# A change to a kernel

A Trainium2 kernel in raw Bass for eight cores. Each change is traced through the code before it is run; then its result is given, and at the end why.

## The inputs

From the reference program:

~~~python
D_MODEL = 1024
BATCH = 8
SEQ = 2048
DEPTH = 1
N_ATTN_HEADS = 8
HEAD_DIM = 64
D_ATTN = N_ATTN_HEADS * HEAD_DIM
D_POOL = D_MODEL - D_ATTN
POOL_WINDOWS = (2, 4, 8, 16)
N_POOL_GROUPS = len(POOL_WINDOWS)
POOL_GROUP_DIM = D_POOL // N_POOL_GROUPS
D_MIX = D_ATTN + D_POOL
D_IN_PROJ = 3 * D_ATTN + D_POOL
MOBA_BLOCK = 256
MOBA_TOPK = 3
Q_CHUNK = 128
ROPE_THETA = 10000.0
D_FF = ((8 * D_MODEL // 3 + 127) // 128) * 128
CONV_WIDTH = 3
RMS_EPS = 1e-6
NEG_INF = -1e30
kernel_name = "hybrid_moba_pool_convffn_layer"
def setup_inputs(seed: int = 0) -> dict:
    key = jax.random.key(seed)
    ks = jax.random.split(key, 16)
    f32 = jnp.float32
    def nrm(k, shape, scale):
        return jax.random.normal(k, shape, f32) * scale
    return {
        "x": nrm(ks[0], (BATCH, SEQ, D_MODEL), 1.0),
        "norm_mix_pre": 1.0 + nrm(ks[1], (DEPTH, D_MODEL), 0.05),
        "w_in": nrm(ks[2], (DEPTH, D_MODEL, D_IN_PROJ), D_MODEL ** -0.5),
        "w_pool": nrm(ks[3], (DEPTH, N_POOL_GROUPS, POOL_GROUP_DIM, POOL_GROUP_DIM), POOL_GROUP_DIM ** -0.5),
        "b_pool": nrm(ks[4], (DEPTH, D_POOL), 0.01),
        "pool_scale": 1.0 + nrm(ks[5], (DEPTH, D_POOL), 0.1),
        "w_out": nrm(ks[6], (DEPTH, D_MIX, D_MODEL), D_MIX ** -0.5),
        "norm_mix_post": 1.0 + nrm(ks[7], (DEPTH, D_MODEL), 0.05),
        "norm_ffn_pre": 1.0 + nrm(ks[8], (DEPTH, D_MODEL), 0.05),
        "w_up": nrm(ks[9], (DEPTH, D_MODEL, 2 * D_FF), D_MODEL ** -0.5),
        "conv_w": nrm(ks[10], (DEPTH, CONV_WIDTH, 1, 2 * D_FF), CONV_WIDTH ** -0.5),
        "conv_b": nrm(ks[11], (DEPTH, 2 * D_FF), 0.01),
        "w_down": nrm(ks[12], (DEPTH, D_FF, D_MODEL), D_FF ** -0.5),
        "norm_ffn_post": 1.0 + nrm(ks[13], (DEPTH, D_MODEL), 0.05),
    }
~~~

## The kernel

This version passes the check below. Parts that the changes do not touch are left out, as marked.

~~~python
import heapq
import numpy as np
from contextlib import ExitStack
import concourse.bass as bass
import concourse.mybir as mybir
from concourse.bass_utils import run_bass_kernel_spmd
from concourse.alu_op_type import AluOpType as ALU
F32 = mybir.dt.float32
BF16 = mybir.dt.bfloat16
AF = mybir.ActivationFunctionType
AX = mybir.AxisListType
S = 2048
D = 1024
NT = 16
NG = 4
H = 8
DH = 64
DFF = 2816
NPAIR = 22
NEG = -30000.0
EPS = 1e-6
SCALE = DH ** -0.5
COMPUTE = ("pe", "act", "dve", "pool")
P_ATT, P_PREP, P_SEC1, P_FFN = 0, 1000000, 2000000, 3000000
class Buf:
    def __init__(self, excl=False):
        self.w = []
        self.r = []
        self.pw = []
        self.excl = excl
        self.use = None
    def rd(self):
        return self.w + self.r if self.excl else list(self.w)
    def wr_new(self):
        deps = self.r + self.w
        self.pw = deps
        self.w = []
        self.r = []
        return list(deps)
    def wr_more(self):
        return list(self.pw)
    def all(self):
        return self.r + self.w
class Use:
    def __init__(self, cands):
        self.cands = cands
        self.ids = None
        self.ops = []
        self.left = 0
        self.b = [Buf(excl=True) for _ in cands[0]]
        for b in self.b:
            b.use = self
class Sched:
    LAT = {("act", "pe"): 0.145, ("dve", "pe"): 0.145, ("pool", "pe"): 0.145, ("pe", "act"): 0.3, ("pe", "dve"): 0.272,
# ... lines 55 to 57 left out
    SLACK = {"pool": 0.4}
    RATE = 320000.0
    CAST = 215000.0
    def __init__(self, nc, st):
        self.nc = nc
        self.st = st
        self.streams = {e: [] for e in COMPUTE + ("sp",)}
        self.sems = {e: st.enter_context(nc.semaphore("s_" + e)) for e in COMPUTE}
        self.dsem = {}
        self.ops = []
        self.order = 0
        self.base = 0
    def _collect(self, eng, rd, wr, wp, deps):
        ds = list(deps)
        for b in rd:
            ds += b.rd()
        for b in wr:
            ds += b.wr_new()
        for b in wp:
            ds += b.wr_more()
            if eng == "pe":
                ds += [h for h in b.w if "pe" in h["alts"]]
        return ds
    def _add(self, o, raw, rd, wr, wp, prio=None):
        seen = set()
        o["raw"] = [d for d in raw if id(d) not in seen and not seen.add(id(d))]
# ... lines 84 to 98 left out
    def cost(eng, n, kind):
# ... lines 100 to 122 left out
        return 0.06, 0.06
    def op(self, eng, fn, rd=(), wr=(), wp=(), deps=(), n=512, kind=None, slack=None):
        raw = self._collect(eng, rd, wr, wp, deps)
        alts = {eng: (fn,) + self.cost(eng, n, kind)}
        o = dict(kind="op", sig=False, seq=0, alts=alts, slack=0.15 if slack is None else slack)
        return self._add(o, raw, rd, wr, wp)
    def either(self, fns, n, kinds=None, **kw):
        o = self.op("act", None, n=n, **kw)
        o["alts"] = {e: (fns[e],) + self.cost(e, n, (kinds or {}).get(e)) for e in fns}
        return o
    def dma(self, queue, key, pairs, rd=(), wr=(), wp=(), deps=(), nbytes=524288, cast=False, prio=None):
        raw = self._collect(queue, rd, wr, wp, deps)
        if key not in self.dsem:
            self.dsem[key] = [self.st.enter_context(self.nc.semaphore("d_" + key)), 0]
        fn = lambda e: [e.dma_start(out=o_, in_=i_) for (o_, i_) in pairs]
        o = dict(kind="dma", key=key, sig=False, seq=0, slack=0.0, ndma=len(pairs), nbytes=nbytes, cast=cast,
                 alts={queue: (fn, (0.62 if queue == "pool" else 0.45) * len(pairs), 0.0)})
        return self._add(o, raw, rd, wr, wp, prio)
    def schedule(self):
# ... lines 142 to 167 left out
        while done < len(ops):
            best = None
            for e in self.streams:
                while avail[e] and "t0" in avail[e][0][2]:
                    heapq.heappop(avail[e])
                while wait[e] and "t0" in wait[e][0][3]:
                    heapq.heappop(wait[e])
                if avail[e]:
# ... lines 176 to 183 left out
            t, _, e = best
            while wait[e] and wait[e][0][0] <= t + 1e-9:
                c = heapq.heappop(wait[e])
                heapq.heappush(avail[e], c[1:])
# ... lines 188 to 255 left out
    def emit(self, block):
        self.schedule()
        for e, s in self.streams.items():
            for o in s:
                best = {}
                o["deps"] = []
                for d in o["raw"]:
                    if d["kind"] == "dma":
                        o["deps"].append(d)
                    elif not (d["eng"] == "pe" and e == "pe"):
                        if d["eng"] not in best or best[d["eng"]]["pos"] < d["pos"]:
                            best[d["eng"]] = d
                for d in best.values():
                    d["sig"] = True
                    o["deps"].append(d)
        keyq = {}
        for e, s in self.streams.items():
            n = 0
            for o in s:
                if o["kind"] == "dma":
                    assert keyq.setdefault(o["key"], e) == e, "dma key used from two queues"
                    self.dsem[o["key"]][1] += 16 * o["ndma"]
                    o["seq"] = self.dsem[o["key"]][1]
                    o["sem"] = self.dsem[o["key"]][0]
                elif o["sig"]:
                    n += 1
                    o["seq"] = n
                    o["sem"] = self.sems[e]
        def make(eng):
            def body(e):
                waited = {}
                for o in self.streams[eng]:
                    need = {}
                    for d in o["deps"]:
                        k = "d_" + d["key"] if d["kind"] == "dma" else d["eng"]
                        if k not in need or need[k][1] < d["seq"]:
                            need[k] = (d["sem"], d["seq"])
                    for k, (sem, val) in need.items():
                        if waited.get(k, 0) < val:
                            e.wait_ge(sem, val)
                            waited[k] = val
                    ins = o["fn"](e)
                    if o["kind"] == "dma":
                        for i in ins:
                            i.then_inc(o["sem"], 16)
                    elif o["sig"]:
                        ins.then_inc(o["sem"], 1)
            return body
        block.sync(make("sp"))
        block.gpsimd(make("pool"))
        block.scalar(make("act"))
        block.vector(make("dve"))
        block.tensor(make("pe"))
LAST = {}
def build():
    nc = bass.Bass("TRN2", target_bir_lowering=False)
    def din(name, shape):
        return nc.dram_tensor(name, list(shape), F32, kind="ExternalInput").ap()
# ... lines 314 to 329 left out
    out_d = nc.dram_tensor("out", [S, D], F32, kind="ExternalOutput").ap()
    x1_d = nc.dram_tensor("x1s", [S, D], F32, kind="Internal").ap()
    with ExitStack() as st:
        MEM = st.enter_context(nc.sbuf_tensor("MEM", [128, 53184], F32))
        top = [0]
        def carve(n):
            a = top[0]
            top[0] += n
            assert top[0] <= 53184, top[0]
            return a
        def f32v(a, n):
            return MEM[:, a:a + n]
        def b16v(a, n):
            return MEM[:, a:a + n].bitcast(BF16)
# ... lines 344 to 349 left out
        n1a = [f32v(aWIN + 6144 + i * 1024, 1024) for i in range(2)]
        n1b = [f32v(aWIN + 6144 + i * 1024, 1024) for i in range(2)]
        KT = [b16v(aKT + i * 2048, 2048).rearrange("p (h n) -> p h n", h=8) for i in range(4)]
        wst = [f32v(a, 2048).rearrange("p (c n) -> p c n", c=8) for a in (aKT + 2048, aKT + 4096, aKT + 6144, aQT + 2048, aXS, aXS + 2048)]
        QT = [b16v(aQT + i * 2048, 2048).rearrange("p (h n) -> p h n", h=8) for i in range(2)]
        gbuf = [b16v(aST + i * 512 if i < 3 else (aKT + (i - 3) * 512 if i < 19 else aQT + 2048 + (i - 19) * 512), 512)
                for i in range(NPAIR)]
        VA = b16v(aVA, 4224).rearrange("p (t h n) -> p t h n", t=NT, h=H)
        yb = [b16v(aVA + 5184 + i * 256, 256).rearrange("p (q n) -> p q n", q=4) for i in range(2)]
        wd = [b16v(aVA + c * 512 if c < 12 else aWIN + (c - 12) * 512, 512) for c in range(NPAIR)]
        HY = b16v(aHY, 8192).rearrange("p (c n) -> p c n", c=8)
        xs = [f32v(aXS + i * 1024, 1024) for i in range(4)]
        xn = [b16v(a, 512) for a in (aXN, aXN + 512, aPT, aPT + 512)]
        rpt = [f32v(aRP + i * 1024, 1024).rearrange("p (a n) -> p a n", a=2) for i in range(2)]
        rtmp = [f32v(aRP + 2048 + i * 512, 512) for i in range(4)]
        tA = [f32v(aRP + i * 1024, 1024) for i in range(4)]
        stg = [[b16v(aST + i * 512 + s * 256, 256) for s in range(2)] for i in range(3)]
        g_fpost = f32v(aGP, 1024)
        poolA = b16v(aPL, 768).rearrange("p (a g n) -> p a g n", a=3, g=4)
        wpool = b16v(aPL + 768, 256).rearrange("p (g n) -> p g n", g=4)
        uring = b16v(aPL + 1024, 1280).rearrange("p (t n) -> p t n", t=5)
        diffs = [b16v(aPL + 2304 + i * 256, 256) for i in range(2)]
        PT = [b16v(aPT + i * 256, 256) for i in range(8)]
# ... lines 373 to 376 left out
        sm = f32v(carve(160), 160)
        sq = [sm[:, 16 * i:16 * i + 16] for i in range(3)]
        rs = [sm[:, 48 + 16 * i:64 + 16 * i] for i in range(3)]
        rv = [sm[:, 96 + 16 * i:112 + 16 * i] for i in range(3)]
        mhalf = sm[:, 144:145]
        pbs = sm[:, 148:152]
        aMK = carve(192)
# ... lines 384 to 392 left out
        MBT = MEM[0:64, aGM:aGM + 256].bitcast(BF16)
        aT8 = carve(256)
        top8 = f32v(aT8, 256).rearrange("p (a j) -> p a j", j=8)
        MB = b16v(carve(128), 128)
        aCW, aHL = aT8, aMK
        cwb = f32v(aCW, 176).rearrange("p (c k) -> p c k", c=44)
        halo = f32v(aHL, 88).rearrange("p (c k) -> p c k", c=44)
        corr = f32v(aHL + 88, 88).rearrange("p (c k) -> p c k", c=44)
        PS = [st.enter_context(nc.psum_tensor("ps%d" % i, [128, 1024], F32)) for i in range(4)]
        bk = [PS[i // 2][:, (i % 2) * 512:(i % 2) * 512 + 512] for i in range(8)]
        bkh = [b.bitcast(BF16) for b in bk]
        ALL8 = [(i,) for i in range(8)]
        HI4 = [(i,) for i in range(4, 8)]
        QKB, PVB = [(0,), (1,)], [(2,), (3,)]
        HIP = [(4, 5), (6, 7)]
        ALLP = [(2 * i, 2 * i + 1) for i in range(4)]
        rest = [ALL8]
        block = st.enter_context(nc.Block())
        sc = Sched(nc, st)
        op, dma = sc.op, sc.dma
        B = {}
        def buf(name):
            if name not in B:
                B[name] = Buf()
            return B[name]
        def W(first, b):
            return dict(wr=[b]) if first else dict(wp=[b])
        sc.base = P_PREP
        cstf = f32v(aT8, 256)
        op("pool", lambda e: e.memset(mhalf, -0.5), wr=[buf("mhalf")], n=1, kind="set")
        op("act", lambda e: e.activation(out=sm[:, 145:146], in_=mhalf, func=AF.Exp), rd=[buf("mhalf")], wr=[buf("tl")], n=1)
        def zero_rows(a, name, deps=()):
            op("dve", lambda e: e.memset(MEM[64:72, a:a + 2048], 0.0), wr=[buf(name)], deps=deps, n=1650)
# ... lines 426 to 428 left out
        def va_ones(half, deps=()):
            op("dve", lambda e: e.memset(MEM[:, aVA + 2112 * half:aVA + 2112 * half + 2112].rearrange(
                "p (a n) -> p a n", n=33)[:, :, 32:33], ones), wr=[buf("VAones%d" % half)], deps=deps, n=64)
        va_ones(0)
        op("dve", lambda e: e.memset(kmD, 0.0), wr=[buf("kmD")], n=128)
        def load_x(tt, deps=()):
            s = tt % 4
            dma("sp", "fx%d" % s, [(xs[s], x_d[tt * 128:(tt + 1) * 128, :])], wr=[buf("xs%d" % s)], deps=deps)
        def load_rope(G, deps=()):
            s = G % 2
            dma("sp", "rp%d" % s, [(rpt[s], rope_d[G])], wr=[buf("rp%d" % s)], deps=deps)
        xsrc = {}
        for tt in range(NT):
            xsrc[tt] = (xs[tt % 4], buf("xs%d" % (tt % 4)))
        for i in range(3):
            xsrc[4 + i] = (f32v(aVA + 2112 + 1024 * i, 1024), buf("x%d" % (4 + i)))
        xsrc[7] = (f32v(aGP, 1024), buf("x7"))
        def first_x(tt, deps=()):
            return dma("sp", "xf%d" % tt, [(xsrc[tt][0], x_d[tt * 128:(tt + 1) * 128, :])], wr=[xsrc[tt][1]], deps=deps)
        WCH = [("qk", i) for i in (0, 2, 1, 3)] + [("vu", i) for i in range(4)]
        wslot = [0, 1, 2, 3, 4, 5, 0, 1]
        wst_al = {}
        def load_w(n):
            kind, i = WCH[n]
            src = w_qk_d[i] if kind == "qk" else w_vu_d[i]
            k = wslot[n]
            dma("sp", "ws%d" % k, [(wst[k], src)], wr=[buf("ws%d" % k)], deps=wst_al.get(n, ()), nbytes=1048576)
        def cast_w(n):
            kind, i = WCH[n]
            st_, sb = wst[wslot[n]], buf("ws%d" % wslot[n])
            for c in range(8):
                dst = wqk[i][:, c, :] if kind == "qk" else wvu[i // 2][:, c, (i % 2) * 256:(i % 2) * 256 + 256]
                db = buf("wqk%d" % i) if kind == "qk" else buf("wvu%d" % i)
                first = c == 0
                sc.either(dict(
                    dve=lambda e, c=c, dst=dst: e.tensor_scalar(out=dst, in0=st_[:, c, :], scalar1=gcol[:, c:c + 1],
                                                                scalar2=None, op0=ALU.mult),
                    act=lambda e, c=c, dst=dst: e.activation(out=dst, in_=st_[:, c, :], func=AF.Copy,
                                                             scale=gcol[:, c:c + 1])),
                    256, dict(dve="x2", act="sb"), rd=[sb, buf("gcol")], **W(first, db))
        for tt in range(4):
            first_x(tt)
            if tt == 0:
                dma("sp", "cst", [(cstf, idtri_d.rearrange("p a n -> p (a n)"))], wr=[buf("top8")], nbytes=131072)
        op("dve", lambda e: e.tensor_copy(out=MEM[:, aCS:aCS + 128].bitcast(BF16), in_=cstf), rd=[buf("top8")], wr=[buf("cst")],
           n=256)
        dma("sp", "c0", [(gcol, gcol_d)], wr=[buf("gcol")], nbytes=4096)
        load_w(0)
        load_w(1)
        dma("sp", "rp0", [(rpt[0], rope_d[0])], wr=[buf("rp0")])
        dma("sp", "c1", [(colp, colp_d), (hm, hm_d)], wr=[buf("c1")], nbytes=8000)
        for n in range(2, 4):
            load_w(n)
        def rsqrt(i, tt):
            v, y, s = rv[i][:, tt:tt + 1], rs[i][:, tt:tt + 1], sq[i][:, tt:tt + 1]
            op("pool", lambda e: e.tensor_scalar(out=v, in0=s, scalar1=1.0 / D, scalar2=EPS, op0=ALU.mult, op1=ALU.add),
               rd=[buf("sq%d_%d" % (i, tt))], wr=[buf("rv%d_%d" % (i, tt))], kind="one")
            op("pool", lambda e: e.tensor_tensor(out=y, in0=v, in1=mhalf, op=ALU.pow),
               rd=[buf("rv%d_%d" % (i, tt)), buf("mhalf")], wr=[buf("rs%d_%d" % (i, tt))], kind="pow")
            return buf("rs%d_%d" % (i, tt))
        hT_b = [buf("hT%d" % t) for t in range(NT)]
        yT_b = [buf("yT%d" % g) for g in range(NG)]
        hT2_b = [buf("hT2_%d" % t) for t in range(NT)]
        VA_b = [buf("VA%d" % t) for t in range(NT)]
        nstg = [0]
        def prep_norm(tt):
            xa, xab = xsrc[tt]
            xi = tt if tt < 4 else tt % 2
            xb = buf("xn%d" % xi)
            op("act", lambda e: e.activation(out=xn[xi], in_=xa, func=AF.Square, accum_out=sq[0][:, tt:tt + 1]),
               rd=[xab], wr=[xb, buf("sq0_%d" % tt)], n=1024, kind="acc")
            rb = rsqrt(0, tt)
            sc.either(dict(
                dve=lambda e: e.tensor_scalar(out=xn[xi], in0=xa, scalar1=rs[0][:, tt:tt + 1], scalar2=None, op0=ALU.mult),
                act=lambda e: e.activation(out=xn[xi], in_=xa, func=AF.Copy, scale=rs[0][:, tt:tt + 1])),
                1024, dict(dve="x2", act="sb"), rd=[xab, rb], wr=[xb])
            return lambda: transposes(tt, xb, hT_b[tt], xi, 0.0 if tt < 4 else 0.8)
        def transposes(tt, xb, dst_b, xi, slack):
            u = Use(rest[0])
            for c in range(8):
                tr = op("pe", lambda e, c=c: e.transpose(out=bkh[u.ids[0]][:, c * 128:(c + 1) * 128],
                                                    in_=xn[xi][:, c * 128:(c + 1) * 128], identity=ident),
                   rd=[xb, buf("cst")], n=128, slack=slack, **W(c == 0, u.b[0]))
            def src():
                return bkh[u.ids[0]].rearrange("p (c n) -> p c n", c=8)
            dst = HY[:, :, tt * 128:(tt + 1) * 128]
            sc.either(dict(act=lambda e: e.copy(out=dst, in_=src()), dve=lambda e: e.tensor_copy(out=dst, in_=src())),
                      1024, dict(dve="x2"), rd=u.b, wr=[dst_b])
            return tr
        def qk_unit(G, kind, hg):
            wi = (0 if kind == "k" else 2) + hg
            bb = [Use(rest[0]), Use(rest[0])]
            for s in range(2):
                for c in range(8):
                    op("pe", lambda e, c=c, s=s: e.matmul(bk[bb[s].ids[0]], lhsT=wqk[wi][:, c, s * 128:(s + 1) * 128],
                                                          rhs=HY[:, c, G * 512:(G + 1) * 512], start=(c == 0), stop=(c == 7)),
                       rd=[buf("wqk%d" % wi)] + hT_b[4 * G:4 * G + 4], **W(c == 0, bb[s].b[0]))
            rb = buf("rp%d" % (G % 2))
            t_b = [buf("rt%d" % i) for i in range(4)]
            for i, (s, a) in enumerate(((0, 0), (0, 1), (1, 1), (1, 0))):
                op("dve", lambda e, i=i, s=s, a=a: e.tensor_tensor(out=rtmp[i], in0=bk[bb[s].ids[0]], in1=rpt[G % 2][:, a, :],
                                                                  op=ALU.mult),
                   rd=[bb[s].b[0], rb], wr=[t_b[i]])
            k_ = nstg[0] % 3
            nstg[0] += 1
            sb_ = [buf("stg%d_%d" % (k_, s)) for s in range(2)]
            op("pool", lambda e: e.tensor_tensor(out=stg[k_][0], in0=rtmp[0], in1=rtmp[2], op=ALU.subtract),
               rd=[t_b[0], t_b[2]], wr=[sb_[0]])
            op("pool", lambda e: e.tensor_tensor(out=stg[k_][1], in0=rtmp[3], in1=rtmp[1], op=ALU.add),
               rd=[t_b[1], t_b[3]], wr=[sb_[1]])
            if kind == "k":
                dst, db = KT[G], buf("KT%d_%d" % (G, hg))
                alias = buf("ws%d" % (G - 1)).all() if G else []
            else:
                dst, db = QT[G % 2], buf("QT%d_%d" % (G % 2, hg))
                alias = buf("ws3").all() if G == 1 else []
            for s in range(2):
                dma("pool" if G == 0 else "sp", "sg%d%d_%d" % (G == 0, k_, s), [(dst[32 * s:32 * s + 32, 4 * hg:4 * hg + 4, :], stg[k_][s])],
                    rd=[sb_[s]], deps=alias, nbytes=131072, **W(s == 0, db))
            if kind == "k":
                for s in range(2):
                    op("dve", lambda e, s=s: e.tensor_reduce(out=ksum[:, s, :], in_=stg[k_][s].rearrange("p (j n) -> p j n", j=2),
                                                             axis=AX.X, op=ALU.add),
                       rd=[sb_[s]], wr=[buf("ksum%d" % s)])
                    op("dve", lambda e, s=s: e.tensor_tensor(
                        out=kmD[:, hg, s, :, 2 * G:2 * G + 2], in0=ksum[:, s, :].unsqueeze(1).to_broadcast([128, 4, 2]),
                        in1=hm.unsqueeze(2).to_broadcast([128, 4, 2]), op=ALU.mult),
                       rd=[buf("ksum%d" % s), buf("c1")], wp=[buf("kmD")], n=8)
            return k_
        def gating(G, ks):
            u = Use(rest[0])
            def g_v():
                return bk[u.ids[0]][:, 0:256]
            def mT():
                return bkh[u.ids[0]][0:64, 512:1024]
# ... lines 564 to 572 left out
            def tab(a):
                return mk[:, a, 2 * G:2 * G + 2, :].unsqueeze(2).to_broadcast([128, 2, 16, 8])
            def v4(ap):
                return ap.rearrange("p (q r j) -> p q r j", q=2, r=16)
# ... lines 577 to 586 left out
            for q in range(2):
                op("dve", lambda e, q=q: e.tensor_tensor(
                    out=MB[:, q * 128:(q + 1) * 128].rearrange("p (i j h) -> p i h j", i=2, h=8),
                    in0=gm[:, q * 128:(q + 1) * 128].rearrange("p (i h j) -> p i h j", i=2, h=8),
                    in1=mk[:, 2, 2 * G + q, :].unsqueeze(1).unsqueeze(1).to_broadcast([128, 2, 8, 8]), op=ALU.add),
                   rd=[gmb, buf("mk")], n=800, **W(q == 0, buf("MB")))
            for i in range(4):
# ... lines 594 to 599 left out
        def vu1(tt, s):
            u = Use(rest[0])
            nh = 2 if tt < 4 else 1
            for hf in range(nh):
                ca, cb = (hf * 256, hf * 256 + 256) if nh == 2 else (0, 512)
                for c in range(8):
                    op("pe", lambda e, c=c, ca=ca, cb=cb: e.matmul(
                        bk[u.ids[0]][:, ca:cb], lhsT=HY[:, c, tt * 128:(tt + 1) * 128], rhs=wvu[s][:, c, ca:cb],
                        start=(c == 0), stop=(c == 7)),
                       rd=[buf("wvu%d" % (2 * s + q)) for q in range(2) if ca < 256 * q + 256 and cb > 256 * q] + [hT_b[tt]],
                       n=cb - ca, **W(hf == 0 and c == 0, u.b[0]))
            if s == 0:
                dst = VA[:, tt, :, 0:64]
                def src():
                    return bk[u.ids[0]].rearrange("p (h n) -> p h n", h=H)
                sc.either(dict(act=lambda e: e.copy(out=dst, in_=src()), dve=lambda e: e.tensor_copy(out=dst, in_=src())),
                          512, rd=u.b, wr=[VA_b[tt]])
            else:
                dst = uring[:, tt % 5, :]
                sc.either(dict(act=lambda e: e.copy(out=dst, in_=bk[u.ids[0]]),
                               dve=lambda e: e.tensor_copy(out=dst, in_=bk[u.ids[0]])),
                          512, rd=u.b, wr=[buf("ur%d" % (tt % 5))])
        op("pool", lambda e: e.tensor_tensor(out=pbs, in0=colp[:, 0:4], in1=colp[:, 4:8], op=ALU.mult), rd=[buf("c1")],
           wr=[buf("pbs")], kind="one")
        def pool_mix(G):
            for g in range(4):
                b = [Use(rest[0]), Use(rest[0])]
                for i in range(4):
                    tt = 4 * G + i
                    op("pe", lambda e, g=g, i=i, tt=tt, b=b: e.matmul(
                        bk[b[0].ids[0]][:, i * 128:(i + 1) * 128], lhsT=uring[:, tt % 5, g * 128:(g + 1) * 128],
                        rhs=poolA[:, 2 if tt == 0 else 0, g, :], start=True, stop=(tt == 0)),
                       rd=[buf("ur%d" % (tt % 5)), buf("poolc")], n=128, **W(i == 0, b[0].b[0]))
                    if tt > 0:
                        op("pe", lambda e, g=g, i=i, tt=tt, b=b: e.matmul(
                            bk[b[0].ids[0]][:, i * 128:(i + 1) * 128], lhsT=uring[:, (tt - 1) % 5, g * 128:(g + 1) * 128],
                            rhs=poolA[:, 1, g, :], start=False, stop=True),
                           rd=[buf("ur%d" % ((tt - 1) % 5)), buf("poolc")], wp=[b[0].b[0]], n=128)
                df = diffs[g % 2]
                op("act", lambda e, df=df, b=b: e.copy(out=df, in_=bk[b[0].ids[0]]), rd=[b[0].b[0]], wr=[buf("df%d" % (g % 2))])
                op("pe", lambda e, g=g, df=df, b=b: e.matmul(bk[b[1].ids[0]], lhsT=wpool[:, g, :], rhs=df, start=True, stop=True),
                   rd=[buf("df%d" % (g % 2)), buf("poolc")], wr=[b[1].b[0]])
                dst = HY[:, 4 + g, G * 512:(G + 1) * 512]
                sc.either(dict(
                    dve=lambda e, g=g, b=b, dst=dst: e.tensor_scalar(
                        out=dst, in0=bk[b[1].ids[0]], scalar1=colp[:, g:g + 1], scalar2=colp[:, 4 + g:5 + g],
                        op0=ALU.add, op1=ALU.mult),
                    act=lambda e, g=g, b=b, dst=dst: e.activation(
                        out=dst, in_=bk[b[1].ids[0]], func=AF.Identity, scale=colp[:, 4 + g:5 + g], bias=pbs[:, g:g + 1])),
                    512, dict(act="ptr", dve="ptr"), rd=[b[1].b[0], buf("c1"), buf("pbs")], wp=[yT_b[G]])
        def attn(G):
            nkt = 4 * G + 4
            its = [(h, kt) for h in range(H) for kt in range(nkt)]
            N = len(its)
            qu = [Use(QKB) for _ in its]
            pu = [Use(PVB) for _ in range(H)]
            def qk(n):
                h, kt = its[n]
                nd = kt - 4 * G
                c0 = max(0, nd) * 128
                u = qu[n]
                op("pe", lambda e: e.matmul(bk[u.ids[0]][:, c0:512], lhsT=KT[kt // 4][0:72, h, (kt % 4) * 128:(kt % 4) * 128 + 128],
                                            rhs=QT[G % 2][0:72, h, c0:512], start=True, stop=(nd < 0)),
                   rd=[buf("KT%d_%d" % (kt // 4, h // 4)), buf("QT%d_%d" % (G % 2, h // 4)),
                       buf("QTm%d" % (G % 2)), buf("KTind%d" % (kt // 4))], wr=u.b, n=512 - c0)
                if nd >= 0:
                    op("pe", lambda e: e.matmul(bk[u.ids[0]][:, c0:c0 + 128], lhsT=ident, rhs=tri, start=False, stop=True),
                       rd=[buf("cst")], wp=u.b, n=128)
            qk(0)
            qk(1)
            for n in range(N):
                h, kt = its[n]
                c0 = max(0, kt - 4 * G) * 128
                u, pb, p = qu[n], pu[h], n % 8
                op("act", lambda e, c0=c0, u=u, p=p: e.activation(out=PT[p][:, c0:512], in_=bk[u.ids[0]][:, c0:512], func=AF.Exp,
                                                                  scale=SCALE),
                   rd=u.b, wr=[buf("PT%d" % p)], n=512 - c0)
                for qb in range(c0 // 128, 4):
                    op("pe", lambda e, h=h, kt=kt, qb=qb, p=p, pb=pb: e.matmul(
                        bk[pb.ids[0]][:, qb * 65:qb * 65 + 65], lhsT=PT[p][:, qb * 128:qb * 128 + 128], rhs=VA[:, kt, h, 0:65],
                        start=(kt == 0 and qb == 0), stop=(kt == nkt - 1)),
                       rd=[buf("PT%d" % p), VA_b[kt], buf("VAones%d" % (kt // 8))], n=128, **W(kt == 0 and qb == 0, pb.b[0]))
                if n + 2 < N:
                    qk(n + 2)
                if kt == nkt - 1:
                    r, k = h % 2, (h // 2) % 2
                    rcb, ybb = buf("rec%d" % r), buf("yb%d" % k)
                    def pv(pb=pb):
                        return bk[pb.ids[0]][:, 0:260].rearrange("p (q n) -> p q n", q=4)
                    op("dve", lambda e, r=r, pv=pv: e.reciprocal(out=rec[:, r, :], in_=pv()[:, :, 64]),
                       rd=[pb.b[0]], wr=[rcb], n=4, kind="x8")
                    op("dve", lambda e, r=r, k=k, pv=pv: e.tensor_tensor(
                        out=yb[k][:, :, 64 * r:64 * r + 64], in0=pv()[:, :, 0:64],
                        in1=rec[:, r, :].unsqueeze(2).to_broadcast([128, 4, 64]), op=ALU.mult),
                       rd=[pb.b[0], rcb], n=256, **W(r == 0, ybb))
                    if r == 1:
                        tu = Use(HI4)
                        for qb in range(4):
                            op("pe", lambda e, qb=qb, k=k, tu=tu: e.transpose(
                                out=bkh[tu.ids[0]][:, qb * 128:qb * 128 + 128], in_=yb[k][:, qb, :], identity=ident),
                               rd=[ybb, buf("cst")], n=128, slack=0.3, **W(qb == 0, tu.b[0]))
                        dst = HY[:, h // 2, G * 512:(G + 1) * 512]
                        def src(tu=tu):
                            return bkh[tu.ids[0]][:, 0:512]
                        sc.either(dict(act=lambda e, dst=dst, src=src: e.copy(out=dst, in_=src()),
                                       dve=lambda e, dst=dst, src=src: e.tensor_copy(out=dst, in_=src())),
                                  512, dict(dve="x2"), rd=tu.b, wp=[yT_b[G]])
        x1w = [None] * NT
        bulk = []
        def ps(u):
            return PS[u.ids[0] // 2]
        last_sec = []
        def sec1(tt):
            G, s, u = tt // 4, tt % 4, Use(HIP if tt < 12 else ALLP)
            load_x(tt)
            for dh in range(2):
                for c in range(8):
                    mm = op("pe", lambda e, c=c, dh=dh: e.matmul(
                        ps(u)[:, dh * 512:(dh + 1) * 512], lhsT=HY[:, c, tt * 128:(tt + 1) * 128],
                        rhs=w_out_sb[:, c, dh * 512:(dh + 1) * 512], start=(c == 0), stop=(c == 7)),
                       rd=[yT_b[G], buf("w_out%d" % dh)], deps=last_sec if c == 0 else (), **W(c == 0, u.b[dh]))
            last_sec[:] = [mm]
            xb, nb, xsb = buf("xn%d" % (tt % 2)), buf("n1a%d" % (tt % 2)), buf("xs%d" % s)
            op("act", lambda e: e.activation(out=n1a[tt % 2], in_=ps(u)[:, :], func=AF.Square, accum_out=sq[1][:, tt:tt + 1]),
               rd=u.b, wr=[nb, buf("sq1_%d" % tt)], n=1024, kind="acc")
            rb = rsqrt(1, tt)
            op("dve", lambda e: e.scalar_tensor_tensor(out=n1a[tt % 2], in0=ps(u)[:, :], scalar=rs[1][:, tt:tt + 1], in1=g_post,
                                                       op0=ALU.mult, op1=ALU.mult),
               rd=u.b + [rb, buf("g12")], wr=[nb], n=1024)
            op("pool", lambda e: e.tensor_tensor(out=xs[s], in0=n1a[tt % 2], in1=xs[s], op=ALU.add),
               rd=[nb], wr=[xsb], n=1024)
            x1w[tt] = dma("sp", "x1w%d" % s, [(x1_d[tt * 128:(tt + 1) * 128, :], xs[s])], rd=[xsb])
            op("act", lambda e: e.activation(out=n1a[tt % 2], in_=xs[s], func=AF.Square, accum_out=sq[2][:, tt:tt + 1]),
               rd=[xsb], wr=[nb, buf("sq2_%d" % tt)], n=1024, kind="acc")
            rb2 = rsqrt(2, tt)
            op("dve", lambda e: e.scalar_tensor_tensor(out=xn[tt % 2], in0=xs[s], scalar=rs[2][:, tt:tt + 1], in1=g_fpre,
                                                       op0=ALU.mult, op1=ALU.mult),
               rd=[xsb, rb2, buf("g12")], wr=[xb], n=1024)
            transposes(tt, xb, hT2_b[tt], tt % 2, 1.0)
        tA_b = [buf("tA%d" % i) for i in range(4)]
        g_b = [buf("gb%d" % i) for i in range(NPAIR)]
        nwu = [0]
        wu_alias = [[] for _ in range(6)]
        def load_wu(n):
            s = n % 6
            dma("pool", "wu%d" % s, [(wu[s], w_up_d[n % NPAIR])], wr=[buf("wu%d" % s)], deps=wu_alias[s] if n < 6 else (),
                nbytes=1048576, cast=True)
        def up_section(g, alias_tA, alias_g, extra=None):
            prev = [None]
            halo_al = union(["mk"])
            unit = []
            for p in range(NPAIR):
                first = None
                n = g * NPAIR + p
                ws = n % 6
                for half in range(2):
# ... lines 756 to 759 left out
                    for c in range(8):
                        for tb in range(2):
                            mm = op("pe", lambda e, c=c, half=half, pr=pr, ws=ws, tb=tb: e.matmul(
                                bk[pr.ids[tb]], lhsT=wu[ws][:, c, half * 128:(half + 1) * 128],
                                rhs=HY[:, c, g * 1024 + tb * 512:g * 1024 + tb * 512 + 512],
                                start=(c == 0), stop=(c == 7)),
# ... lines 766 to 769 left out
                    unit = [mm]
                    pb = pr.b
                    op("act", lambda e, pr=pr, ch=ch, ts=ts: e.activation(
                        out=tA[ts], in_=ps(pr)[:, :], func=AF.Identity, scale=cwb[:, ch, 2:3], bias=cwb[:, ch, 3:4]),
                       rd=pb + [buf("cwb")], wr=[tA_b[ts]], deps=alias_tA if u < 4 else (), n=1024, kind="ptr")
                    op("dve", lambda e, pr=pr, ch=ch, ts=ts: e.scalar_tensor_tensor(
                        out=tA[ts][:, 1:1024], in0=ps(pr)[:, 0:1023], scalar=cwb[:, ch, 1:2], in1=tA[ts][:, 1:1024],
                        op0=ALU.mult, op1=ALU.add), rd=pb, wr=[tA_b[ts]], n=1024)
                    op("dve", lambda e, pr=pr, ch=ch, ts=ts: e.scalar_tensor_tensor(
                        out=tA[ts][:, 2:1024], in0=ps(pr)[:, 0:1022], scalar=cwb[:, ch, 0:1], in1=tA[ts][:, 2:1024],
                        op0=ALU.mult, op1=ALU.add), rd=pb, wr=[tA_b[ts]], n=1024)
                    if g == 0:
                        op("dve", lambda e, pr=pr, ch=ch: e.tensor_copy(out=halo[:, ch, :], in_=ps(pr)[:, 1022:1024]),
                           rd=pb, n=2, deps=halo_al, **W(ch == 0, buf("halo")))
                    else:
                        op("dve", lambda e, ch=ch, ts=ts: e.tensor_tensor(
                            out=tA[ts][:, 0:2], in0=tA[ts][:, 0:2], in1=corr[:, ch, :], op=ALU.add),
                           rd=[buf("corr")], wr=[tA_b[ts]], n=2)
                if n + 6 < 2 * NPAIR:
# ... lines 789 to 792 left out
                def fin(n=n, p=p):
                    tg, tv = (2 * n) % 4, (2 * n + 1) % 4
                    op("act", lambda e: e.activation(out=tA[tg], in_=tA[tg], func=AF.Silu), rd=[tA_b[tg]], wr=[tA_b[tg]],
                       deps=last_exp if n < 4 else (), n=1024, kind="sb")
                    op("pool", lambda e: e.tensor_tensor(out=gbuf[p], in0=tA[tg], in1=tA[tv], op=ALU.mult),
                       rd=[tA_b[tg], tA_b[tv]], wr=[g_b[p]], deps=alias_g(p) if g == 0 else (), n=1024)
                if prev[0] is not None:
                    prev[0]()
                prev[0] = fin
                if extra is not None:
                    extra(p)
            prev[0]()
        outs = []
        def last_tile(p, s):
            nb = [buf("n1b%d" % (i + 2)) for i in range(2)]
            for i in range(2):
                nb[i].r = buf("n1b%d" % i).all()
            n1, acc = n1b[1], [sq[1][:, 0:1], sq[1][:, 1:2]]
            part = rv[1][:, 0:1]
            for hf in range(2):
                cs = slice(hf * 512, hf * 512 + 512)
                op("act", lambda e, cs=cs, hf=hf: e.activation(out=n1b[0][:, cs], in_=ps(p)[:, cs], func=AF.Square,
                                                               accum_out=acc[hf]),
                   rd=[p.b[hf]], wr=[buf("sqx%d" % hf)], deps=buf("n1b0").all(), n=512, kind="acc")
                op("dve", lambda e, cs=cs: e.tensor_tensor(out=n1[:, cs], in0=ps(p)[:, cs], in1=g_fpost[:, cs], op=ALU.mult),
                   rd=[p.b[hf], buf("g3")], wr=[nb[hf]], deps=buf("n1b1").all(), n=512)
            op("pool", lambda e: e.tensor_scalar(out=part, in0=acc[0], scalar1=1.0 / D, scalar2=EPS, op0=ALU.mult, op1=ALU.add),
               rd=[buf("sqx0")], wr=[buf("part")], kind="one")
            op("pool", lambda e: e.tensor_scalar(out=rv[1][:, 1:2], in0=acc[1], scalar1=1.0 / D, scalar2=part, op0=ALU.mult,
                                                 op1=ALU.add), rd=[buf("sqx1"), buf("part")], wr=[buf("rvx")], kind="one")
            op("pool", lambda e: e.tensor_tensor(out=rs[1][:, 0:1], in0=rv[1][:, 1:2], in1=mhalf, op=ALU.pow),
               rd=[buf("rvx"), buf("mhalf")], wr=[buf("rsx")], kind="pow")
            for hf in range(2):
                cs = slice(hf * 512, hf * 512 + 512)
                fb = buf("fin%d" % hf)
                op("dve", lambda e, cs=cs: e.scalar_tensor_tensor(out=xs[s][:, cs], in0=n1[:, cs], scalar=rs[1][:, 0:1],
                                                                  in1=xs[s][:, cs], op0=ALU.mult, op1=ALU.add),
                   rd=[nb[hf], buf("rsx"), buf("xs%d" % s)], wr=[fb], n=512)
                outs.append(dma("sp", "of%d" % hf, [(out_d[(NT - 1) * 128:NT * 128, cs], xs[s][:, cs])], rd=[fb], nbytes=262144))
        def down(g):
            for i in range(8):
                tt = 8 * g + i
                p, s = Use(ALLP), tt % 4
                xsb = buf("xs%d" % s)
                dma("sp", "x%d" % s, [(xs[s], x1_d[tt * 128:(tt + 1) * 128, :])], wr=[xsb], deps=[x1w[tt]])
                order = [(dh, c) for c in range(NPAIR) for dh in range(2)] if i == 0 else \
                    [(dh, c) for dh in range(2) for c in range(NPAIR)]
                for dh, c in order:
                    op("pe", lambda e, c=c, dh=dh, i=i, p=p: e.matmul(
                        bk[p.ids[dh]], lhsT=gbuf[c][:, i * 128:(i + 1) * 128], rhs=wd[c][:, dh * 512:(dh + 1) * 512],
                        start=(c == 0), stop=(c == NPAIR - 1)),
                       rd=[g_b[c], buf("wd%d" % c)], **W(c == 0, p.b[dh]))
                if tt == NT - 1:
                    last_tile(p, s)
                    continue
                nb = buf("n1b%d" % (tt % 2))
                op("act", lambda e, p=p, tt=tt: e.activation(out=n1b[tt % 2], in_=ps(p)[:, :], func=AF.Square,
                                                             accum_out=sq[0][:, tt:tt + 1]),
                   rd=p.b, wr=[nb, buf("sq0_%d" % tt)], deps=n1_alias, n=1024, kind="acc")
                rb = rsqrt(0, tt)
                op("dve", lambda e, p=p, tt=tt: e.scalar_tensor_tensor(
                    out=n1b[tt % 2], in0=ps(p)[:, :], scalar=rs[0][:, tt:tt + 1], in1=g_fpost, op0=ALU.mult, op1=ALU.mult),
                   rd=p.b + [rb, buf("g3")], wr=[nb], n=1024)
                op("dve", lambda e, tt=tt, s=s: e.tensor_tensor(out=xs[s], in0=n1b[tt % 2], in1=xs[s], op=ALU.add),
                   rd=[nb], wr=[xsb], n=1024)
                outs.append(dma("sp", "o%d" % s, [(out_d[tt * 128:(tt + 1) * 128, :], xs[s])], rd=[xsb]))
        def union(names):
            return sum([buf(n).all() for n in names], [])
        def norms(G):
            sc.base = P_PREP
            late = [prep_norm(tt) for tt in range(4 * G, 4 * G + 4)] if G == 0 else []
            for f in late:
                f()
            for tt in range(4 * G, 4 * G + 4) if G else ():
                prep_norm(tt)()
        def qk_all(G):
            ks = []
            for kind, hg in (("k", 0), ("q", 0), ("k", 1), ("q", 1)):
                k_ = qk_unit(G, kind, hg)
                if kind == "q":
                    ks.append(k_)
            return ks
        def next_x(G):
            for tt in range(4 * G, 4 * G + 4):
                load_x(tt, bulk)
            load_rope(G, bulk)
        def vu(G, s):
            for tt in range(4 * G, 4 * G + 4):
                vu1(tt, s)
            if s == 1:
                yT_b[G].pw = sum([hT_b[4 * G + i].all() for i in range(4)], [])
        def prep(G):
            norms(G)
            ks = qk_all(G)
            gating(G, ks)
            vu(G, 0)
            vu(G, 1)
            if G < 3:
                next_x(G + 1)
            pool_mix(G)
# ... lines 893 to 899 left out
        for tt in range(4, 8):
# ... lines 901 to 929 left out
        sc.base = P_ATT
        attn(0)
        sc.base = P_PREP
# ... lines 933 to 937 left out
        sc.base = P_ATT
        attn(1)
        sc.base = P_PREP
# ... lines 941 to 945 left out
        sc.base = P_SEC1
# ... lines 947 to 955 left out
        sc.base = P_ATT
        attn(2)
        sc.base = P_SEC1
        for tt in range(8):
            sec1(tt)
        sc.base = P_ATT
# ... lines 962 to 971 left out
        sc.base = P_SEC1
        for tt in range(8, 12):
            sec1(tt)
        sc.base = P_FFN
# ... lines 976 to 981 left out
        def alias_g(p):
            return st_al if p < 3 else (k_al if p < 19 else q_al[1])
        def load_wd(c, dep=()):
            al = va_al if c < 12 else union(["w_out0", "w_out1", "g12"])
            dma("pool", "wd%d" % c, [(wd[c], w_down_v[:, c, :])], wr=[buf("wd%d" % c)], deps=al + list(dep), cast=True)
        def late(p):
            if p in (2, 4, 6, 8):
                sec1(11 + p // 2)
# ... lines 990 to 1036 left out
    cs = np.stack([np.cos(ang), np.sin(ang)], axis=0).astype(f)
    rope = np.repeat(cs.reshape(2, NG, 512, 32).transpose(1, 3, 0, 2), 4, axis=1)
    mk = np.zeros((3, 8, 8), f)
    for qb in range(8):
# ... lines 1041 to 1049 left out
    poolA = np.zeros((3, 4, 128, 128), f)
# ... lines 1051 to 1054 left out
        poolA[0, g] = band / w - (t == tp)
        poolA[1, g] = ((t + 128 - tp) < w) / w
        cnt = np.minimum(t + 1, w)
        poolA[2, g] = band / cnt - (t == tp)
    poolc = np.concatenate([poolA.transpose(2, 0, 1, 3).reshape(128, 1536),
                            np.asarray(inputs["w_pool"][0], f).transpose(1, 0, 2).reshape(128, 512)], axis=1)
# ... lines 1061 to 1068 left out
_NC_CACHE = {}
def kernel(**inputs):
    shared = host_prep(inputs)
    x = np.asarray(inputs["x"], np.float32)
    if "nc" not in _NC_CACHE:
        _NC_CACHE["nc"] = build()
    nc = _NC_CACHE["nc"]
    in_maps = [dict(shared, x=np.ascontiguousarray(x[b])) for b in range(8)]
    res = run_bass_kernel_spmd(nc, in_maps, core_ids=list(range(8)))
    return np.stack([r["out"] for r in res.results], axis=0).astype(np.float32)
~~~

## The check

Each version is built for the chip and then run in the instruction-level simulator with its race detector on. The run must end, and the outputs must be finite and agree with the reference within bounds. A version can fail by a data race, a semaphore race, a deadlock, NaN or inf, wrong values, a read of memory that it has not written, or a refusal by the build. The simulator fills memory that was never written with NaN and refuses most reads of bytes that still belong to an earlier tile.

## Change 1, to the kernel above

~~~diff
--- before.py
+++ after.py
@@ -403,7 +403,7 @@
         bkh = [b.bitcast(BF16) for b in bk]
         ALL8 = [(i,) for i in range(8)]
         HI4 = [(i,) for i in range(4, 8)]
-        QKB, PVB = [(0,), (1,)], [(2,), (3,)]
+        QKB, PVB = [(0,), (1,), (2,)], [(3,), (2,)]
         HIP = [(4, 5), (6, 7)]
         ALLP = [(2 * i, 2 * i + 1) for i in range(4)]
         rest = [ALL8]
@@ -480,11 +480,9 @@
         for n in range(2, 4):
             load_w(n)
         def rsqrt(i, tt):
-            v, y, s = rv[i][:, tt:tt + 1], rs[i][:, tt:tt + 1], sq[i][:, tt:tt + 1]
-            op("pool", lambda e: e.tensor_scalar(out=v, in0=s, scalar1=1.0 / D, scalar2=EPS, op0=ALU.mult, op1=ALU.add),
-               rd=[buf("sq%d_%d" % (i, tt))], wr=[buf("rv%d_%d" % (i, tt))], kind="one")
-            op("pool", lambda e: e.tensor_tensor(out=y, in0=v, in1=mhalf, op=ALU.pow),
-               rd=[buf("rv%d_%d" % (i, tt)), buf("mhalf")], wr=[buf("rs%d_%d" % (i, tt))], kind="pow")
+            y, s = rs[i][:, tt:tt + 1], sq[i][:, tt:tt + 1]
+            op("pool", lambda e: e.scalar_tensor_tensor(out=y, in0=s, scalar=EPS, in1=mhalf, op0=ALU.add, op1=ALU.pow),
+               rd=[buf("sq%d_%d" % (i, tt)), buf("mhalf")], wr=[buf("rs%d_%d" % (i, tt))], kind="pow")
             return buf("rs%d_%d" % (i, tt))
         hT_b = [buf("hT%d" % t) for t in range(NT)]
         yT_b = [buf("yT%d" % g) for g in range(NG)]
@@ -495,7 +493,7 @@
             xa, xab = xsrc[tt]
             xi = tt if tt < 4 else tt % 2
             xb = buf("xn%d" % xi)
-            op("act", lambda e: e.activation(out=xn[xi], in_=xa, func=AF.Square, accum_out=sq[0][:, tt:tt + 1]),
+            op("act", lambda e: e.activation(out=xn[xi], in_=xa, func=AF.Square, scale=1.0 / 32, accum_out=sq[0][:, tt:tt + 1]),
                rd=[xab], wr=[xb, buf("sq0_%d" % tt)], n=1024, kind="acc")
             rb = rsqrt(0, tt)
             sc.either(dict(
@@ -512,8 +510,10 @@
             def src():
                 return bkh[u.ids[0]].rearrange("p (c n) -> p c n", c=8)
             dst = HY[:, :, tt * 128:(tt + 1) * 128]
-            sc.either(dict(act=lambda e: e.copy(out=dst, in_=src()), dve=lambda e: e.tensor_copy(out=dst, in_=src())),
-                      1024, dict(dve="x2"), rd=u.b, wr=[dst_b])
+            fns = dict(act=lambda e: e.copy(out=dst, in_=src()), dve=lambda e: e.tensor_copy(out=dst, in_=src()))
+            if slack == 0.0:
+                del fns["dve"]
+            sc.either(fns, 1024, dict(dve="x2"), rd=u.b, wr=[dst_b])
             return tr
         def qk_unit(G, kind, hg):
             wi = (0 if kind == "k" else 2) + hg
@@ -632,9 +632,9 @@
                        rd=[buf("ur%d" % (tt % 5)), buf("poolc")], n=128, **W(i == 0, b[0].b[0]))
                     if tt > 0:
                         op("pe", lambda e, g=g, i=i, tt=tt, b=b: e.matmul(
-                            bk[b[0].ids[0]][:, i * 128:(i + 1) * 128], lhsT=uring[:, (tt - 1) % 5, g * 128:(g + 1) * 128],
-                            rhs=poolA[:, 1, g, :], start=False, stop=True),
-                           rd=[buf("ur%d" % ((tt - 1) % 5)), buf("poolc")], wp=[b[0].b[0]], n=128)
+                            bk[b[0].ids[0]][:, i * 128:i * 128 + 16], lhsT=uring[:, (tt - 1) % 5, g * 128:(g + 1) * 128],
+                            rhs=poolA[:, 1, g, 0:16], start=False, stop=True),
+                           rd=[buf("ur%d" % ((tt - 1) % 5)), buf("poolc")], wp=[b[0].b[0]], n=64)
                 df = diffs[g % 2]
                 op("act", lambda e, df=df, b=b: e.copy(out=df, in_=bk[b[0].ids[0]]), rd=[b[0].b[0]], wr=[buf("df%d" % (g % 2))])
                 op("pe", lambda e, g=g, df=df, b=b: e.matmul(bk[b[1].ids[0]], lhsT=wpool[:, g, :], rhs=df, start=True, stop=True),
@@ -678,7 +678,7 @@
                     op("pe", lambda e, h=h, kt=kt, qb=qb, p=p, pb=pb: e.matmul(
                         bk[pb.ids[0]][:, qb * 65:qb * 65 + 65], lhsT=PT[p][:, qb * 128:qb * 128 + 128], rhs=VA[:, kt, h, 0:65],
                         start=(kt == 0 and qb == 0), stop=(kt == nkt - 1)),
-                       rd=[buf("PT%d" % p), VA_b[kt], buf("VAones%d" % (kt // 8))], n=128, **W(kt == 0 and qb == 0, pb.b[0]))
+                       rd=[buf("PT%d" % p), VA_b[kt], buf("VAones%d" % (kt // 8))], n=64, **W(kt == 0 and qb == 0, pb.b[0]))
                 if n + 2 < N:
                     qk(n + 2)
                 if kt == nkt - 1:
@@ -720,7 +720,7 @@
                        rd=[yT_b[G], buf("w_out%d" % dh)], deps=last_sec if c == 0 else (), **W(c == 0, u.b[dh]))
             last_sec[:] = [mm]
             xb, nb, xsb = buf("xn%d" % (tt % 2)), buf("n1a%d" % (tt % 2)), buf("xs%d" % s)
-            op("act", lambda e: e.activation(out=n1a[tt % 2], in_=ps(u)[:, :], func=AF.Square, accum_out=sq[1][:, tt:tt + 1]),
+            op("act", lambda e: e.activation(out=n1a[tt % 2], in_=ps(u)[:, :], func=AF.Square, scale=1.0 / 32, accum_out=sq[1][:, tt:tt + 1]),
                rd=u.b, wr=[nb, buf("sq1_%d" % tt)], n=1024, kind="acc")
             rb = rsqrt(1, tt)
             op("dve", lambda e: e.scalar_tensor_tensor(out=n1a[tt % 2], in0=ps(u)[:, :], scalar=rs[1][:, tt:tt + 1], in1=g_post,
@@ -729,7 +729,7 @@
             op("pool", lambda e: e.tensor_tensor(out=xs[s], in0=n1a[tt % 2], in1=xs[s], op=ALU.add),
                rd=[nb], wr=[xsb], n=1024)
             x1w[tt] = dma("sp", "x1w%d" % s, [(x1_d[tt * 128:(tt + 1) * 128, :], xs[s])], rd=[xsb])
-            op("act", lambda e: e.activation(out=n1a[tt % 2], in_=xs[s], func=AF.Square, accum_out=sq[2][:, tt:tt + 1]),
+            op("act", lambda e: e.activation(out=n1a[tt % 2], in_=xs[s], func=AF.Square, scale=1.0 / 32, accum_out=sq[2][:, tt:tt + 1]),
                rd=[xsb], wr=[nb, buf("sq2_%d" % tt)], n=1024, kind="acc")
             rb2 = rsqrt(2, tt)
             op("dve", lambda e: e.scalar_tensor_tensor(out=xn[tt % 2], in0=xs[s], scalar=rs[2][:, tt:tt + 1], in1=g_fpre,
@@ -811,17 +811,15 @@
             part = rv[1][:, 0:1]
             for hf in range(2):
                 cs = slice(hf * 512, hf * 512 + 512)
-                op("act", lambda e, cs=cs, hf=hf: e.activation(out=n1b[0][:, cs], in_=ps(p)[:, cs], func=AF.Square,
+                op("act", lambda e, cs=cs, hf=hf: e.activation(out=n1b[0][:, cs], in_=ps(p)[:, cs], func=AF.Square, scale=1.0 / 32,
                                                                accum_out=acc[hf]),
                    rd=[p.b[hf]], wr=[buf("sqx%d" % hf)], deps=buf("n1b0").all(), n=512, kind="acc")
                 op("dve", lambda e, cs=cs: e.tensor_tensor(out=n1[:, cs], in0=ps(p)[:, cs], in1=g_fpost[:, cs], op=ALU.mult),
                    rd=[p.b[hf], buf("g3")], wr=[nb[hf]], deps=buf("n1b1").all(), n=512)
-            op("pool", lambda e: e.tensor_scalar(out=part, in0=acc[0], scalar1=1.0 / D, scalar2=EPS, op0=ALU.mult, op1=ALU.add),
-               rd=[buf("sqx0")], wr=[buf("part")], kind="one")
-            op("pool", lambda e: e.tensor_scalar(out=rv[1][:, 1:2], in0=acc[1], scalar1=1.0 / D, scalar2=part, op0=ALU.mult,
-                                                 op1=ALU.add), rd=[buf("sqx1"), buf("part")], wr=[buf("rvx")], kind="one")
-            op("pool", lambda e: e.tensor_tensor(out=rs[1][:, 0:1], in0=rv[1][:, 1:2], in1=mhalf, op=ALU.pow),
-               rd=[buf("rvx"), buf("mhalf")], wr=[buf("rsx")], kind="pow")
+            op("dve", lambda e: e.tensor_scalar(out=part, in0=acc[0], scalar1=EPS, scalar2=None, op0=ALU.add),
+               rd=[buf("sqx0")], wr=[buf("part")], n=1)
+            op("dve", lambda e: e.scalar_tensor_tensor(out=rs[1][:, 0:1], in0=acc[1], scalar=part, in1=mhalf, op0=ALU.add, op1=ALU.pow),
+               rd=[buf("sqx1"), buf("part"), buf("mhalf")], wr=[buf("rsx")], n=1)
             for hf in range(2):
                 cs = slice(hf * 512, hf * 512 + 512)
                 fb = buf("fin%d" % hf)
@@ -846,7 +844,7 @@
                     last_tile(p, s)
                     continue
                 nb = buf("n1b%d" % (tt % 2))
-                op("act", lambda e, p=p, tt=tt: e.activation(out=n1b[tt % 2], in_=ps(p)[:, :], func=AF.Square,
+                op("act", lambda e, p=p, tt=tt: e.activation(out=n1b[tt % 2], in_=ps(p)[:, :], func=AF.Square, scale=1.0 / 32,
                                                              accum_out=sq[0][:, tt:tt + 1]),
                    rd=p.b, wr=[nb, buf("sq0_%d" % tt)], deps=n1_alias, n=1024, kind="acc")
                 rb = rsqrt(0, tt)
~~~

### Trace

**Step 1. The hunks in order.**
- a. `QKB` becomes banks 0, 1, 2 and `PVB` becomes banks 3, 2. Bank 2 is now a candidate for both.
- b. `rsqrt`: two pool instructions become one `scalar_tensor_tensor`, from `sq` and `mhalf` to `rs`. `rv` is no longer written there.
- c. `prep_norm`: the Square gets `scale=1.0 / 32`.
- d. `transposes`: the `dve` alternative is deleted when `slack == 0.0`.
- e. `pool_mix`: the previous-tile matmul covers 16 columns instead of 128, `n=64`.
- f. `attn`: the PV matmul's `n` goes from 128 to 64.
- g. `sec1`: both Squares get the scale.
- h. `last_tile`: scaled Squares; three pool instructions become two on `dve`, over `sq[1]`, `rv[1]`, `rs[1]`, `mhalf`.
- i. `down`: the Square gets the scale.

**Step 2. Bank 2 in two lists: data.** Can a QK tile and a PV accumulator be live in bank 2 together? Each is a `Use`, with its bank chosen through `u.ids`. The passing code already has overlapping lists: `HI4` beside `HIP`, and `ALL8` beside `QKB`. One bank therefore already passes between owners from different lists. The new tuples have the same one-bank form, and `self.b = [Buf(excl=True) for _ in cands[0]]` makes one Buf each. The assignment is inside `schedule`, which is partly left out. The printed lines show a single kind of claim, with no list-specific state.

**Step 3. Bank 2: written bits.** Does a PV group keep correct bits after a QK tile used its bank? At kt=0, qb=0 the matmul has `start=True`. The Trainium skill's PSUM page states that this clears the bits of the whole 2 KiB bank over the written quadrants. qb=1, 2, 3 at kt=0 write columns 65.., 130.., 195.. with clear bits, so they overwrite. From kt=1 they accumulate. A QK tile next in bank 2 begins with `start=True` over c0:512, and the triangle matmul adds at c0:c0+128. Interleaving the two inside bank 2 would destroy PV sums, but that needs two live owners, which Step 2 addresses. PV order within a head is kept by `ds += [h for h in b.w if "pe" in h["alts"]]`.

**Step 4. Bank 2: deadlock.** Could claims form a cycle? G=0 is tightest: 4 kt per head, with PT slots n % 8 covering two heads. QK n=0, 1, 2 may hold banks 0, 1, 2. Each needs only its exp to release it, and PT0..PT2 are free. Head 0's PV takes bank 3. Head 1's PV begins at n=4 and takes 2 if free; otherwise it waits for a QK exp or for head 0's reciprocal and multiply. The exp at n=8 rewrites PT0, so it needs the PV at n=0 done, and head 0's accumulator was opened by that very matmul. In a middle trip, n=16 needs n=8's PV, which opens head 2. Head 2 needs bank 3 or 2, released by head 0 or 1, or by a QK tile in bank 2. If that QK tile is n=16, its exp waits for head 2's PV at n=8, while bank 3 may still hold head 1. Head 1 finishes on n=4..7, whose exps use PT4..PT7 and wait on no later PV. Bank 3 therefore comes free. A cycle needs head h+1 opened before head h, yet head h's first PV is ready earlier and only needs PT, VA tile 0 and the ones. At n=127 nothing follows. The selection rule is partly left out, so a small chance remains.

**Step 5. New rsqrt, values.** Before: (sum/1024 + EPS)^-0.5. Now Square(x/32) sums to sum/1024, since 32² = 1024 = `D`, and `op0=ALU.add` with EPS then `op1=ALU.pow` with -0.5 gives the same. Does every caller have the scale? `rsqrt(0, tt)` is called in `prep_norm` and `down`, `rsqrt(1, tt)` and `rsqrt(2, tt)` in `sec1`. All four Squares changed. The other output of each Square (`xn`, `n1a`, `n1b`) is rewritten from the original source before use, so its scaling is never consumed.

**Step 6. New rsqrt, legality and order.** Operands are [128,1] fp32 in SBUF, so the PSUM ban on GpSimd is not touched. `pow` on pool with `mhalf` as a tensor already runs, as did an immediate scalar there. The Trainium skill does not say whether GpSimd takes a `scalar_tensor_tensor`; this stays the open risk. Reads are named: `sq%d_%d` and `mhalf`, and `rs%d_%d` is written. A reused column such as `sq0_3` in `down` waits on the pool reader through `wr_new`. The intermediate `rv` disappears with its own wait, and no printed line reads `rv` outside `last_tile`.

**Step 7. Only act for the first four copies.** `prep_norm` passes 0.0 for tt < 4. `either` builds `for e in fns`, so the surplus `dve` kind is ignored. `fns` is local to each call, and `sec1` passes 1.0. ScalarE may read bf16 from PSUM and write SBUF, so the single alternative is legal.

**Step 8. Sixteen columns in pool_mix.** Are entries lost? `poolA[1, g] = ((t + 128 - tp) < w) / w`, with tp at most 127 and w at most 16. For w=16 and tp=127, t + 1 < 16 gives t ≤ 14. The axis assignment of t and tp is left out, but `transpose(2, 0, 1, 3)` places the contracted token on partitions, so the free axis must be output t. Columns 0:16 hold every nonzero. The first matmul of each i has `start=True` and covers all 128 columns, so columns 16..127 are written. i=1's start clears the bits of i=0, already complete; for i=3 likewise. Between i's start and its 16-column add the PE dependency preserves order. Columns 16..127 get no `stop=True`, but `last_mm` has no observable effect on hardware, and QK's diagonal tiles already use a narrow closing matmul.

**Step 9. PV `n=64`.** This alters only the cost and perhaps the order chosen; semaphores are generated after scheduling from `raw`.

**Step 10. last_tile.** acc[0] and acc[1] each hold a half sum over 1024. `part = acc0 + EPS`, then (acc1 + part)^-0.5, which is correct. All operands are SBUF fp32. `part` is a pointer scalar read right after DVE wrote it, which the Trainium skill warns is stale without a semaphore. `emit` drops same-engine dependencies only for pe-pe, so the `buf("part")` read gets `wait_ge`. The same holds for `rsx`. `mhalf` comes from pool and is named. Column 0 of `rs[1]` was last read by DVE in `sec1(0)`; DVE is a strict FIFO, so the wait for `buf("part")` covers that earlier read too, and that reader had waited on its pool writer. `sq[1]` columns 0 and 1 were read by pool `rsqrt` before the DVE work that led to the FFN, and the ACT rewrite lies behind that chain. The start partition is 0 for all inputs, so the quadrant hang does not apply. Whether DVE accepts `pow` as op1 is not stated by the Trainium skill.

**Step 11. Weighing.** No definite fault is found. The open risks are the build refusing the GpSimd `scalar_tensor_tensor`, and bank 2's double role. The riskiest new access is PV in bank 2 after a QK tile, closed by `start=(kt == 0 and qb == 0)` together with the `Use` claim. The forecast is a pass.

Verdict before the run: it passes the check (chance of passing: 75 in 100).

### Result

The version was refused by the build.

~~~text
ValueError: I-371: Engine Pool is invalid for TensorScalarPtr instruction. Must be DVE. A scalar_tensor_tensor runs only on the Vector engine (DVE), and the compiler refuses the program. Use nc.vector.scalar_tensor_tensor
  line 1005, in build: sc.emit(block)
  line 305, in emit: block.gpsimd(make("pool"))
  line 297, in body: ins = o["fn"](e)
  line 484, in <lambda>: op("pool", lambda e: e.scalar_tensor_tensor(out=y, in0=s, scalar=EPS, in1=mhalf, op0=ALU.add, op1=ALU.pow),
~~~

## Trying a fix

Step 6 named this as the open risk. I-371 refuses `rsqrt`'s pool `scalar_tensor_tensor` (line 484, reached through emit's line 305) as TensorScalarPtr. The fused instruction needs `dve`, where `last_tile` already puts its own; no other printed one is on pool.

~~~diff
--- before.py
+++ after.py
@@ -482,6 +482,6 @@
         def rsqrt(i, tt):
             y, s = rs[i][:, tt:tt + 1], sq[i][:, tt:tt + 1]
-            op("pool", lambda e: e.scalar_tensor_tensor(out=y, in0=s, scalar=EPS, in1=mhalf, op0=ALU.add, op1=ALU.pow),
-               rd=[buf("sq%d_%d" % (i, tt)), buf("mhalf")], wr=[buf("rs%d_%d" % (i, tt))], kind="pow")
+            op("dve", lambda e: e.scalar_tensor_tensor(out=y, in0=s, scalar=EPS, in1=mhalf, op0=ALU.add, op1=ALU.pow),
+               rd=[buf("sq%d_%d" % (i, tt)), buf("mhalf")], wr=[buf("rs%d_%d" % (i, tt))], n=1)
             return buf("rs%d_%d" % (i, tt))
         hT_b = [buf("hT%d" % t) for t in range(NT)]
~~~

The message itself names DVE as the legal engine. `emit` keeps same-engine DVE dependencies, so each reader of `rs` still waits, and `mhalf` still waits on pool. `n=1` without a kind is a cost form `last_tile` uses. The schedule changes, and the DVE program was never reached, so `pow` as `op1` there and the double role of bank 2 remain untested. These risks look smaller than the chance of a pass. Chance of passing: 80 in 100.

The patched version was refused by the build.

~~~text
DOES NOT COMPILE: (TensorScalarPtr: I-2482)Source Kernel "build:"File "kernel.py",line 484 [INTERNAL_ERROR] [NCC_IXCG864] ISA check failed
 6# 0x000055ED42BDF59B in bin/walrus_driver
[cut]
~~~

### A second try, on top of the first

The first try cured I-371, but the build now reaches a fault that it hid: moving the instruction to `dve` fell short. I-2482, again TensorScalarPtr at line 484, fails the ISA check NCC_IXCG864; the rest is cut and names no field. Every unchanged printed DVE `scalar_tensor_tensor` uses mult or add; the new one has `op1=ALU.pow`, so that is the likely refused part. The unchanged code raised to `mhalf` only by pool's `tensor_tensor`. Change 1 fused that power into `rsqrt`, and again into `last_tile`, which has the same slip. Each needs its add apart from a pool `tensor_tensor` power, with the intermediate back in `rv`. The 1/32 scale stays, so each add takes only EPS, or EPS and the other half sum; `last_tile` keeps its adds on `dve`.

~~~diff
--- before.py
+++ after.py
@@ -481,7 +481,9 @@
             load_w(n)
         def rsqrt(i, tt):
-            y, s = rs[i][:, tt:tt + 1], sq[i][:, tt:tt + 1]
-            op("dve", lambda e: e.scalar_tensor_tensor(out=y, in0=s, scalar=EPS, in1=mhalf, op0=ALU.add, op1=ALU.pow),
-               rd=[buf("sq%d_%d" % (i, tt)), buf("mhalf")], wr=[buf("rs%d_%d" % (i, tt))], n=1)
+            v, y, s = rv[i][:, tt:tt + 1], rs[i][:, tt:tt + 1], sq[i][:, tt:tt + 1]
+            op("pool", lambda e: e.tensor_scalar(out=v, in0=s, scalar1=EPS, scalar2=None, op0=ALU.add),
+               rd=[buf("sq%d_%d" % (i, tt))], wr=[buf("rv%d_%d" % (i, tt))], kind="one")
+            op("pool", lambda e: e.tensor_tensor(out=y, in0=v, in1=mhalf, op=ALU.pow),
+               rd=[buf("rv%d_%d" % (i, tt)), buf("mhalf")], wr=[buf("rs%d_%d" % (i, tt))], kind="pow")
             return buf("rs%d_%d" % (i, tt))
         hT_b = [buf("hT%d" % t) for t in range(NT)]
@@ -819,6 +821,8 @@
             op("dve", lambda e: e.tensor_scalar(out=part, in0=acc[0], scalar1=EPS, scalar2=None, op0=ALU.add),
                rd=[buf("sqx0")], wr=[buf("part")], n=1)
-            op("dve", lambda e: e.scalar_tensor_tensor(out=rs[1][:, 0:1], in0=acc[1], scalar=part, in1=mhalf, op0=ALU.add, op1=ALU.pow),
-               rd=[buf("sqx1"), buf("part"), buf("mhalf")], wr=[buf("rsx")], n=1)
+            op("dve", lambda e: e.tensor_scalar(out=rv[1][:, 1:2], in0=acc[1], scalar1=part, scalar2=None, op0=ALU.add),
+               rd=[buf("sqx1"), buf("part")], wr=[buf("rvx")], n=1)
+            op("pool", lambda e: e.tensor_tensor(out=rs[1][:, 0:1], in0=rv[1][:, 1:2], in1=mhalf, op=ALU.pow),
+               rd=[buf("rvx"), buf("mhalf")], wr=[buf("rsx")], kind="pow")
             for hf in range(2):
                 cs = slice(hf * 512, hf * 512 + 512)
~~~

Both powers return to the pool form of the passing kernel, and the adds use plain `tensor_scalar`. DVE now rewrites columns 0 and 1 of `rv[1]`, which pool used in `sec1`; DVE had waited there for the pool powers that read them, so the writes are ordered. `buf("part")`, `buf("rvx")` and `buf("rsx")` carry the new waits. The schedule and bank 2's double role remain untested at run time, which is the main risk left. Chance of passing: 85 in 100.

The patched version passed the check.

The check passes, so the patch cures both refusals for it; the patched version was not run on a chip. It gives up the fused power in `rsqrt` and `last_tile`, and keeps the 1/32 scale and the bank lists. The second refusal falls on the instruction that the first try had moved to `dve`, so I-371 had not hidden it: in change 1 that instruction was still on Pool. At `rsqrt` the patch removed the whole `scalar_tensor_tensor`, with its `op1=ALU.pow`, its immediate `scalar=EPS` and its single column, so no run shows which part the ISA check refused. The `last_tile` hunk was not tested alone.

## Why change 1 failed

Two rules decide the case, one after the other. The first, from the first message, goes by instruction and engine, so operand shapes and waits cannot help. The second, borne out by the next run, is that the right engine does not make every form of an instruction legal; the printed part of that message does not name the refused field. Before the change, each printed `scalar_tensor_tensor` stood on `dve` with mult or add and a pointer scalar, and the power was a separate Pool instruction.

On a chip. The build refuses this version, so no program exists and nothing reaches a chip.

The trace in hindsight. Step 6 found the first risk but leaned on `pow` and an immediate scalar already running on Pool. Those belong to `tensor_tensor` and `tensor_scalar`, so the new pair had no precedent in the printed kernel. Step 10 raised the question of `pow` as `op1` on DVE, yet Step 11 left it out of its open risks. The second refusal concerned an instruction of that kind. Step 11 named the first risk and still forecast a pass.

The first try carried the `pow` question forward and still forecast a pass.

Smaller slips: Step 4 takes G=0 but ends at n=127. G=0 has 32 iterations and ends at n=31; 127 belongs to G=3. Step 5 says that each Square's other output is rewritten before use. In `last_tile`, `n1b[0]` is not read afterwards, and neither is the `n1a` output of the second Square in `sec1`.

The bank 2 overlap stays in the patched version, which passed. The DVE `pow` of `last_tile` was replaced before any run had shown whether the build takes it.

To carry over. When a change fuses instructions into a new opcode, check that exact opcode against the engine that issues it, and then its operators and scalar form as well; `tensor_scalar` and `tensor_tensor` on Pool do not license `scalar_tensor_tensor` there, and `mult` or `add` with a pointer scalar on DVE does not license `pow` with an immediate one.
